# A change to a kernel

A Trainium2 kernel in raw Bass. Each change is traced through the code before it is run; then its result is given, and at the end why.

## The inputs

From the reference program:

~~~python
D_MODEL = 1024
BATCH = 1
SEQ = 128
DEPTH = 2
DEC_BATCH = 1
DEC_SEQ = 512
PAST_LEN = 128
GRID_W = 64
Q_BLOCK = 128
HEAD_DIM = 64
ROPE_BASE = 10000.0
EPS = 1e-6
NEG_INF = -1e30
A_HEADS = 4
A_QK = 32
A_V = 64
B_HEADS = 4
B_KV = 2
WINDOW = 128
C_HEADS = 4
C_KV = 2
D_HEADS = 4
D_Q_LORA = 256
D_KV_LORA = 128
D_NOPE = 64
D_ROPE = 32
D_V = 64
D_QK = D_NOPE + D_ROPE
N_BRANCH = 4
BRANCH_W = 256
PEER_HEADS = 8
PEER_KEYS = 128
PEER_EXPERTS = PEER_KEYS * PEER_KEYS
PEER_QDIM = 256
PEER_HALF = PEER_QDIM // 2
PEER_TOPK = 16
PEER_CHUNK = 128
IN_SIZES = (A_HEADS * 2 * A_QK, A_HEADS * 2 * A_QK, A_HEADS * A_V,
            B_HEADS * HEAD_DIM, B_KV * HEAD_DIM, B_KV * HEAD_DIM,
            C_HEADS * HEAD_DIM, C_KV * HEAD_DIM, C_KV * HEAD_DIM,
            D_Q_LORA, D_KV_LORA, D_ROPE, N_BRANCH * D_MODEL)
IN_COLS = sum(IN_SIZES)
kernel_name = 'hybrid_diffusion_prefix_trunk_step'
~~~

The reference program's inputs, by name, type and shape:

~~~text
x_prompt: float32 [1, 128, 1024]
x_sample: float32 [1, 512, 1024]
c: float32 [1, 1024]
cache_a_k: float32 [1, 2, 128, 4, 2, 32]
cache_a_v: float32 [1, 2, 128, 4, 64]
cache_b_k: float32 [1, 2, 128, 2, 64]
cache_b_v: float32 [1, 2, 128, 2, 64]
cache_c_k: float32 [1, 2, 128, 2, 64]
cache_c_v: float32 [1, 2, 128, 2, 64]
cache_d_ckv: float32 [1, 2, 128, 128]
cache_d_krope: float32 [1, 2, 128, 32]
c_ctx: float32 [1024]
ada_w: float32 [2, 1024, 6144]
ada_b: float32 [2, 6144]
norm1_g: float32 [2, 1024]
norm2_g: float32 [2, 1024]
w_in: float32 [2, 1024, 6304]
a_lam: float32 [2, 4, 32]
a_qk_g: float32 [2, 2, 32]
a_subln_g: float32 [2, 64]
b_sink: float32 [2, 4]
b_qk_g: float32 [2, 2, 64]
c_qk_g: float32 [2, 2, 64]
d_qnorm_g: float32 [2, 256]
d_kvnorm_g: float32 [2, 128]
w_d_qb: float32 [2, 256, 384]
w_d_kvb: float32 [2, 128, 512]
d_qk_g: float32 [2, 2, 96]
w_branch: float32 [2, 4, 256, 1024]
w_out: float32 [2, 1024, 1024]
peer_wq: float32 [2, 1024, 2048]
peer_subkeys: float32 [2, 8, 2, 128, 128]
peer_u: float32 [2, 16384, 1024]
peer_v: float32 [2, 16384, 1024]
~~~

## The kernel

This version passes the check below. Parts that the changes do not touch are left out, as marked.

~~~python
import math
from contextlib import ExitStack
import numpy as np
import concourse.bass as bass
from concourse import mybir
F32 = mybir.dt.float32
F32R = mybir.dt.float32r
U32 = mybir.dt.uint32
ALU = mybir.AluOpType
ACT = mybir.ActivationFunctionType
AX = mybir.AxisListType
P = 128
D = 1024
DC = D // P
DEPTH = 2
LAT, CTX, PAST = 512, 128, 128
TOK = LAT + CTX
KEYS = LAT + PAST + CTX
NEWK = LAT + PAST
TILES = TOK // P
# ... lines 21 to 24 left out
A_QK, HD, D_QK, D_NOPE, D_ROPE = 32, 64, 96, 64, 32
HEADS = 4
SCALE = {"A": A_QK ** -0.5, "B": HD ** -0.5, "C": HD ** -0.5, "D": D_QK ** -0.5}
PH, PK, TOPK = 8, 128, 16
SUB = 2 * PH
E1 = PK
AHEAD, BESIDE = 8, 4
# ... lines 32 to 48 stand in the diff
G_AQ, G_AK, G_BQ, G_BK, G_CQ, G_CK = range(128, 134)
G_QA, G_CKV, G_DQ, G_DK, G_SUB = 134, 136, 137, 138, 139
G_LAM, G_SINK, G_LINIT, G_LREST = 140, 268, 272, 273
G_ALL = 274
# ... lines 53 to 59 left out
        self.tensor, self.at, self.end = tensor, start, size
# ... lines 61 to 70 left out
EARLY = TILES * PER_TILE
LATE = E1 - EARLY
# ... lines 73 to 75 left out
def build(nc, xT, csT, consts, trig, vecs, ada, wfm, wv, wdq, wkv, wgate, wout, wq, subk, uT, vtab,
# ... lines 77 to 93 left out
    NBAR = 9
    with ExitStack() as ctx:
        def sb(name, shape, dt=F32):
            return ctx.enter_context(nc.sbuf_tensor(name, shape, dt))
        def sem(name):
            return ctx.enter_context(nc.semaphore(name))
        XT = sb("XT", [P, DC, TOK])
        HT = sb("HT", [P, DC, TOK])
        HR = sb("HR", [P, 2, DC, TOK], F32R)
        UR = sb("UR", [P, 2, 2, D], F32R)
        WR = sb("WR", [P, RING, SLOT])
        CN = sb("CN", [P, C_ALL])
        GN = sb("GN", [P, G_ALL])
        MD = sb("MD", [P, 96])
        CS = sb("CS", [P, 16])
# ... lines 109 to 114 left out
        HB = sb("HB", [P, 4, 2, TOK], F32R)
        GT = sb("GT", [P, 4, TOK])
        HW = sb("HW", [P, 4, TOK])
        PS = ctx.enter_context(nc.psum_tensor("PS", [P, 8, 512], F32))
        PF = PS[:, :, :].rearrange("p a b -> p (a b)")
        def bank(b, n=512, parts=P):
            return PF[0:parts, 512 * b:512 * b + n]
# ... lines 122 to 125 left out
        band = {"prev": CN[:, C_PREV:C_PREV + P], "next": CN[:, C_NEXT:C_NEXT + P]}
        iota = CN[:, C_IOTA:C_IOTA + P]
# ... lines 128 to 133 stand in the diff
        MX, NM_, SU, RC, ES = (SM[:, 104 + 8 * i:112 + 8 * i] for i in range(5))
        a = Arena(AR, 0, AF)
# ... lines 136 to 162 left out
        NSQ, NSTD, NRS = n_.take(DC, TOK), n_.take(TOK), n_.take(TOK)
# ... lines 164 to 176 left out
        AC = HT
        bar, layer_free = sem("phase_ends"), sem("layer_free")
        c_in, l_in, x_in = sem("consts_in"), sem("layer_in"), sem("x_in")
        w_in = [sem(f"weights_in{k}") for k in range(RING)]
        w_used = sem("weights_used")
        cs_ready, mod_copied, lam_sum, lam_exp = sem("cs_ready"), sem("mod_copied"), sem("lam_sum"), sem("lam_exp")
        cs_sig = sem("cs_sig")
        sq_ready, ss_ready, std_ready = sem("norm_squares"), sem("norm_sums"), sem("norm_std")
        pj_ready, y_ready, qs_ready, qstd_ready = sem("proj_ready"), sem("raw_ready"), sem("head_sums"), sem("head_std")
        yn_ready, rot_ready, t1_ready, rope_done = sem("normed"), sem("rotated"), sem("cos_part"), sem("rope_done")
        v_out = sem("v_out")
        st_out = sem("states_out")
        s_ready, nm_ready, exp_done, p_ready = sem("scores"), sem("neg_max"), sem("exp_done"), sem("probs")
        t_ready, pt_ready, pv_done, o_done = sem("probs_turned"), sem("probs_t_out"), sem("pv_done"), sem("heads_out")
        sub_sq, sub_ss, sub_std = sem("sub_squares"), sem("sub_sums"), sem("sub_std")
        g_ready, sg_ready, gm_free = sem("gate_ready"), sem("sigmoid_ready"), sem("gated")
        wo_done, q_done = sem("residual_added"), sem("peer_q_out")
        sc_ready, s_evac, cm_ready, ce_ready, tk_ready = (sem(n) for n in (
# ... lines 195 to 200 stand in the diff
        u_in = [sem(f"u_in{k}") for k in range(2)]
        v_in, g_in = [sem(f"v_in{k}") for k in range(2)], [sem(f"g_in{k}") for k in range(2)]
        u_used, ge_done, h_ready, o_ready, ac_done = (sem(n) for n in (
            "u_used", "gelu_done", "gated_gelu", "expert_sums", "expert_sums_added"))
        a_out, a_in = ([sem(f"{n}{k}") for k in range(2)] for n in ("activations_stored", "activations_in"))
        y_out = sem("y_out")
# ... lines 207 to 218 left out
        def phase_end(eng, l, n):
            eng.drain().then_inc(bar, 1)
            eng.wait_ge(bar, l * (4 * NBAR) + 4 * (n + 1))
            settled(eng)
# ... lines 223 to 228 left out
        def _(sp):
            sp.dma_start(CN[:, :], consts).then_inc(c_in, 16)
            sp.dma_start(CS[:, :], csT).then_inc(c_in, 16)
            sp.dma_start(XT[:, :, :], xT).then_inc(x_in, 16)
            def load(l, n, dst, src):
                sp.wait_ge(w_used, l * BLOCKS + (n + 1))
                sp.dma_start(dst, src).then_inc(w_in[n % RING], 16)
# ... lines 236 to 256 stand in the diff
                        sp.dma_start(WR[:, k, 0:SLOT], wgate[l, i * RING + k]).then_inc(w_in[k], 16)
                for n in range(N_WOUT):
                    load(l, B_WOUT + n, WR[:, (B_WOUT + n) % RING, 0:D], wout[l, n])
                for n in range(N_WQ):
                    if n == RING:
                        sp.wait_ge(bar, l * (4 * NBAR) + 4 * 6)
                        sp.dma_start(SK[:, :, :], subk[l]).then_inc(l_in, 16)
                    load(l, B_WQ + n, WR[:, (B_WQ + n) % RING, 0:D], wq[l, n])
                def load_u(i, step, n):
                    sp.wait_ge(u_split, l * E1 + i * step + (n + 1))
# ... lines 267 to 278 left out
                def late(i, first, last):
                    for k in range(4):
                        if not last or k < 2:
                            load_u(i, 4, first + EARLY + k + 2)
                        if k == 0:
                            sp.wait_ge(bar, l * (4 * NBAR) + 4 * 8)
                        if k % 2 == 0:
                            sp.wait_ge(o_ready, l * (4 * E1) + i * 16 + (4 * first + 4 * k + 8))
                            sp.dma_start(GT[:, k:k + 2, :], pair(gates, i, k, first + EARLY)).then_inc(g_in[k // 2], 16)
                        load_v(i, first + k, first + EARLY + k)
                with sp.Fori(0, LATE // 4 - 1) as i:
                    late(i, 0, False)
                late(0, LATE - 4, True)
# ... lines 292 to 298 stand in the diff
            sp.wait_ge(layer_free, DEPTH + 1)
            sp.dma_start(yT, XT[:, :, :]).then_inc(y_out, 16)
            sp.wait_ge(y_out, 16)
            sp.wait_ge(st_out, 48 * DEPTH)
        @block.tensor
        def _(pe):
            for _ in range(RING):
                pe.nop().then_inc(w_used, 1)
# ... lines 307 to 322 left out
            def halves(l, n):
                m = SPLIT_NO[n]
                pe.wait_ge(split, l * N_SPLIT + (m + 1))
                return lambda w, c: UR[:, m % 2, w, c * P:(c + 1) * P]
            def of_h(h, c, lo, hi):
# ... lines 328 to 334 stand in the diff
                    pe.wait_ge(sq_ready, l * (2 * DC) + (which * DC + c + 1))
                    last = both(cols(0), ones, lambda lo, hi: NSQ[:, c, lo:hi], c == 0, c == DC - 1)
                last.then_inc(ss_ready, 1)
            def project(l, n):
# ... lines 339 to 342 left out
                if kind == "dq":
# ... lines 344 to 350 left out
                    last.then_inc(w_used if j == HEADS - 1 else pj_ready, 1)
                elif kind == "dk":
                    w = weights(l, B_KV)
                    both(cols(base, D_QK), w[:, j * D_QK:(j + 1) * D_QK], lambda lo, hi: KT[:, 4, lo:hi], True, False, KEYS)
                    both(cols(base, D_QK), sel_kr, lambda lo, hi: KR[0:D_ROPE, lo:hi], False, True, KEYS).then_inc(pj_ready, 1)
# ... lines 356 to 361 stand in the diff
                kind, _ = items[n]
                if n not in norm_no:
# ... lines 364 to 404 left out
            def scores(l, u):
                br, j, t, hh = units[u]
                h = 2 * j + hh
                for g in maps_of[u]:
# ... lines 409 to 416 left out
                    else:
                        rows = slice(64 * (h // 2), 64 * (h // 2) + 64)
                        b = 2 if br == "B" else 4
                        q, k = QT[rows, b + h % 2, qcols(t)], KT[rows, 2 if br == "B" else 3, :]
                    at = 1024 * (g % 2)
                    for lo, hi in key_spans(br, t):
# ... lines 423 to 433 stand in the diff
            def weigh(l, u):
                br, j, t, hh = units[u]
# ... lines 436 to 444 left out
                out = PF[64 * hh:64 * hh + 64, 3072 + 512 * (u // 2 % 2):3072 + 512 * (u // 2 % 2) + P]
                for i, kt in enumerate(tiles):
                    last = pe.matmul(out, v(kt), PT[:, u % 2, P * i:P * i + P], start=i == 0, stop=i == len(tiles) - 1)
                last.then_inc(pv_done, 1)
# ... lines 449 to 464 stand in the diff
                    if s == N_FM:
                        values(l)
# ... lines 467 to 474 left out
                d_values(l)
                phase_end(pe, l, 1)
                for s in range(NU + 3):
# ... lines 478 to 484 stand in the diff
                for j in range(2):
                    pe.wait_ge(sub_sq, l * 2 + (j + 1))
                    both(cols(1024 * j), grp64, lambda lo, hi: HSQ[:, j, lo:hi], True, True).then_inc(sub_ss, 1)
# ... lines 488 to 494 stand in the diff
                            last = split_product(cols(1024 * (k % 2)), lambda w, c: UR[:, (SPLIT_NO[B_GATE] + k) % 2, w, c * P:(c + 1) * P],
                                                 c, c == 0, c == DC - 1, of_h, TWO)
                        last.then_inc(g_ready, 1)
# ... lines 498 to 500 left out
                        last.then_inc(w_used, 1)
                pe.wait_ge(gm_free, l * N_GATE + (N_GATE + 2))
                for n in range(N_WOUT):
# ... lines 504 to 509 left out
                    last.then_inc(w_used, 1)
                phase_end(pe, l, 4)
                norm(l, 1)
                phase_end(pe, l, 5)
                for n in range(N_WQ):
                    part = halves(l, B_WQ + n)
# ... lines 516 to 521 stand in the diff
                pe.wait_ge(l_in, l * 96 + 96)
                for t in range(TILES):
# ... lines 524 to 529 left out
                def u_chunk(i, step, n, c):
                    if c == 0:
                        pe.wait_ge(u_split, l * E1 + i * step + (n + 3))
                        pe.wait_ge(ge_done, l * E1 + i * step + (n + 1))
                    last = split_product(cols(1024 * (n % 2)), lambda w, c: UR[:, n % 2, w, c * P:(c + 1) * P],
                                         c, c == 0, c == DC - 1, of_h, TWO)
# ... lines 536 to 549 stand in the diff
                            pe.wait_ge(hot_ready, l * (32 * TILES) + i * BATCHES + (32 * t + m + 1))
                            pe.wait_ge(g_evac, l * (32 * TILES) + i * BATCHES + (32 * t + m + 1))
                            for k in range(4):
                                last = pe.matmul(bank(5 + b)[:, P * k:P * k + P], HOT[:, b, 2 * k, :], HOT[:, b, 2 * k + 1, :],
# ... lines 554 to 578 left out
        def _(act):
# ... lines 580 to 585 left out
            nc.scalar.activation(SM[:, 144:160], CS[:, :], ACT.Sigmoid).then_inc(cs_sig, 1)
            act.wait_ge(x_in, 16)
            def norm(l, which):
                for c in range(DC):
# ... lines 590 to 595 stand in the diff
                kind, j = items[n]
                base = 1024 * (n % 2)
                if n < N_FM or (kind, j) == ("dq", HEADS - 1):
                    used(l, B_FM + n if n < N_FM else B_DQ)
                else:
                    act.wait_ge(pj_ready, l * (2 * HEADS - 1) + (j + 1 if kind == "dq" else HEADS + j))
                if kind == "kr":
                    nc.scalar.copy(KR[0:D_ROPE, 0:LAT], PF[0:D_ROPE, base:base + LAT])
                    nc.scalar.copy(KR[0:D_ROPE, NEWK:KEYS], PF[0:D_ROPE, base + LAT:base + TOK]).then_inc(y_ready, 1)
# ... lines 605 to 615 left out
            def std(l, n):
# ... lines 617 to 624 left out
                nc.scalar.activation(STD[0:parts, n % 2, 0:w], PF[0:parts, 2048:2048 + w], ACT.Sqrt, bias=eps[0:parts],
                                     scale=1.0 / size).then_inc(qstd_ready, 1)
            def exps(l, u):
# ... lines 628 to 630 left out
                for g in maps_of[u]:
# ... lines 632 to 637 left out
                    nc.scalar.activation(PB[:, u % 3, maps[g][1], 0:n], PF[:, 1024 * (g % 2):1024 * (g % 2) + n], ACT.Exp,
                                         bias=NM_[:, s], scale=SCALE[br], accum_out=SU[:, s]).then_inc(exp_done, 1)
            def turned(l, u):
# ... lines 641 to 645 left out
                nc.scalar.copy(PT[:, u % 2, 0:n], PF[:, 2048:2048 + n]).then_inc(pt_ready, 1)
            def heads(l, g):
                br, j, t, _ = units[2 * g]
                act.wait_ge(pv_done, l * NU + (2 * g + 2))
                nc.scalar.copy(OUT[:, 2 * "ABCD".index(br) + j, qcols(t)], bank(6 + g % 2, P)).then_inc(o_done, 1)
            def sigmoid(l, i, k):
                act.wait_ge(g_ready, l * N_GATE + i * 4 + (k + 1))
                act.wait_ge(gm_free, l * N_GATE + i * 4 + (k + 1))
# ... lines 654 to 660 stand in the diff
                nc.scalar.copy(UR[:, m % 2, 0, :], WR[:, n % RING, 0:D]).then_inc(hi_ready, 1)
            with act.Fori(0, DEPTH) as l:
# ... lines 663 to 671 stand in the diff
                    if s == N_FM:
                        for n in range(2, N_V):
                            high(l, B_V + n)
                        used(l, B_V + N_V - 1)
                        for t in range(TILES):
                            nc.scalar.copy(VT[:, t if t < 4 else 5, :], bank(t if t < 4 else 7)).then_inc(v_out, 1)
# ... lines 678 to 688 left out
                for s in range(NU + 4):
                    if s < NU:
                        exps(l, s)
                    if 2 <= s < NU + 2:
# ... lines 693 to 698 stand in the diff
                for j in range(2):
                    act.wait_ge(sub_ss, l * 2 + (j + 1))
                    nc.scalar.activation(HSTD[:, j, :], PF[:, 1024 * j:1024 * j + TOK], ACT.Sqrt, bias=eps,
                                         scale=1.0 / HD).then_inc(sub_std, 1)
# ... lines 703 to 716 stand in the diff
                        sigmoid(l, i, k)
                for k in range(4):
# ... lines 719 to 729 stand in the diff
                        high(l, B_WQ + n + 2)
                    nc.scalar.copy(PQ[:, n, :], PF[:, 1024 * (n % 4):1024 * (n % 4) + TOK]).then_inc(q_done, 1)
                def high_u(i, step, n):
                    act.wait_ge(u_in[n % 2], l * (8 * E1) + i * (8 * step) + 16 * (n // 2 + 1))
                    act.wait_ge(u_used, l * E1 + i * step + (n + 1))
                    nc.scalar.copy(UR[:, n % 2, 0, :], WR[:, n % 2, 0:D]).then_inc(uh_ready, 1)
                def gelu(dst, i, step, n):
                    act.wait_ge(u_used, l * E1 + i * step + (n + 3))
                    nc.scalar.activation(dst, PF[:, 1024 * (n % 2):1024 * (n % 2) + TOK], ACT.Gelu).then_inc(ge_done, 1)
                def early(i, n):
                    high_u(i, 2, n + 2)
                    act.wait_ge(a_out[n % 2], l * (8 * EARLY) + i * 16 + 16 * (n // 2 + 1))
                    gelu(AS[:, n % 2, :], i, 2, n)
                    act.wait_ge(ge_done, l * E1 + i * 2 + (n + 3))
                    act.dma_start(early_rows[i * 2 + n], AS[:, n % 2, :]).then_inc(a_out[n % 2], 16)
                high_u(0, 0, 0)
                high_u(0, 0, 1)
                for t in range(TILES):
# ... lines 748 to 750 left out
                    nc.scalar.copy(SS[:, t % 2, :], PF[:, 0:2048]).then_inc(s_evac, 1)
# ... lines 752 to 755 left out
                    settled(act)
                phase_end(act, l, 6)
# ... lines 758 to 774 stand in the diff
                        for m in range(BATCHES):
                            act.wait_ge(gmm_done, l * (32 * TILES) + i * BATCHES + (32 * t + m + 3))
                            nc.scalar.copy(GB[:, :, bass.ds(i * HALF + 4 * m, 4)],
                                           bank(5 + m % 2).rearrange("p (t e) -> p e t", t=4)).then_inc(g_evac, 1)
# ... lines 779 to 808 left out
        def _(dve):
# ... lines 810 to 813 left out
            for _ in range(2):
                dve.nop().then_inc(gm_free, 1)
                dve.nop().then_inc(ac_done, 1)
            dve.wait_ge(c_in, 32)
            dve.wait_ge(cs_sig, 1)
            nc.vector.tensor_tensor(CS[:, :], CS[:, :], SM[:, 144:160], ALU.mult).then_inc(cs_ready, 1)
            dve.wait_ge(x_in, 16)
            def norm(l, which):
# ... lines 822 to 840 stand in the diff
                        "ckv": lambda: KT[:, 4, :], "qa": lambda: QA[:, j, :],
                        "dq": lambda: DQ[0:D_QK, j, :], "dk": lambda: DK[0:D_QK, j, :]}[kind]()
            def head_norm(l, n):
# ... lines 844 to 847 left out
                gcol = {"aq": G_AQ, "ak": G_AK, "bq": G_BQ, "bk": G_BK, "cq": G_CQ, "ck": G_CK, "qa": G_QA + 1,
# ... lines 849 to 874 left out
            def maxima(l, u):
                br, j, t, hh = units[u]
                for g in maps_of[u]:
                    s = slice(g % 8, g % 8 + 1)
                    n = P * len(key_tiles(br, t))
                    at = 1024 * (g % 2)
# ... lines 881 to 932 left out
            with dve.Fori(0, DEPTH) as l:
# ... lines 934 to 937 left out
                nc.vector.tensor_tensor(GSUB, GN[:, G_SUB:G_SUB + 1], GN[:, G_LREST:G_LREST + 1], ALU.mult)
                dve.drain()
                nc.vector.reduce_sum(LAMS, lamp, AX.X).then_inc(lam_sum, 1)
                dve.wait_ge(lam_exp, l + 1)
# ... lines 942 to 959 stand in the diff
                        head_norm(l, s - 1)
                    if s >= 2:
                        rope(l, s - 2)
                phase_end(dve, l, 1)
                for s in range(NU + 1):
                    if s < NU:
                        maxima(l, s)
# ... lines 967 to 972 stand in the diff
                    dve.drain()
                    nc.vector.scalar_tensor_tensor(OUT[:, j, :], OUT[:, j, :], GSUB, HRS[:, j, :], ALU.mult, ALU.mult)
                phase_end(dve, l, 3)
                with dve.Fori(0, DC) as i:
                    for k in range(4):
                        dve.wait_ge(sg_ready, l * N_GATE + i * 4 + (k + 1))
                        dve.wait_ge(w_used, l * BLOCKS + i * 4 + (RING + B_GATE + k + 1))
# ... lines 980 to 982 left out
                        else:
                            nc.vector.tensor_tensor(GM[:, k % 2, :], SG[:, k % 2, :], br, ALU.mult)
                            dve.drain()
                            nc.vector.tensor_tensor(YS[:, i, :], YS[:, i, :], GM[:, k % 2, :], ALU.add).then_inc(gm_free, 1)
                for n in range(N_WOUT):
                    dve.wait_ge(w_used, l * BLOCKS + (RING + B_WOUT + n + 1))
                    for g, (lo, hi) in enumerate(((0, LAT), (LAT, TOK))):
                        last = nc.vector.scalar_tensor_tensor(XT[:, n, lo:hi], PF[:, 1024 * (n % 2) + lo:1024 * (n % 2) + hi],
                                                              MD4[:, 2, n, g:g + 1], XT[:, n, lo:hi], ALU.mult, ALU.add)
                    last.then_inc(wo_done, 1)
# ... lines 993 to 998 stand in the diff
                c1, c2 = (x.rearrange("p (h k) -> p h k", h=PH) for x in (S1, S2))
# ... lines 1000 to 1048 left out
                def gate_and_add(i, m0, activations):
                    for k in range(4):
                        activations(i, k)
                        if k % 2 == 0:
                            dve.wait_ge(g_in[k // 2], l * (4 * E1) + i * 16 + (4 * m0 + 16))
                        nc.vector.tensor_tensor(HW[:, k, :], HW[:, k, :], GT[:, k, :], ALU.mult)
                        dve.drain()
                        if k % 2 == 0:
                            dve.wait_ge(o_ready, l * (4 * E1) + i * 16 + (4 * (m0 + k) + 8))
                        nc.vector.tensor_copy(HB[:, k, 0, :], HW[:, k, :])
                        dve.drain()
                        nc.vector.tensor_tensor(HB[:, k, 1, :], HW[:, k, :], HB[:, k, 0, :].bitcast(F32), ALU.subtract).then_inc(h_ready, 1)
                    for half in range(2):
                        dve.drain()
                        for d in range(DC):
                            dve.wait_ge(o_ready, l * (4 * E1) + i * 16 + (4 * m0 + 16 + 8 * half + d + 1))
                            nc.vector.tensor_tensor(AC[:, d, :], AC[:, d, :], PF[:, 2048 + 1024 * (d % 2):2048 + 1024 * (d % 2) + TOK],
# ... lines 1066 to 1078 stand in the diff
                        nc.vector.scalar_tensor_tensor(XT[:, c, lo:hi], AC[:, c, lo:hi], MD4[:, 5, c, g:g + 1],
                                                       XT[:, c, lo:hi], ALU.mult, ALU.add)
                phase_end(dve, l, 8)
                dve.drain().then_inc(layer_free, 1)
        @block.gpsimd
        def _(pool):
# ... lines 1085 to 1088 left out
            def low(dst, src, high, sem_):
                nc.gpsimd.tensor_tensor(dst, src, high.bitcast(F32), ALU.subtract).then_inc(sem_, 1)
            def low_block(l, n):
                m = SPLIT_NO[n]
# ... lines 1093 to 1099 stand in the diff
                    r = rope_no[n]
                    parts = D_QK if kind in ("dq", "dk") else P
                    tab = {"a": 0, "b": 1, "c": 1, "d": 2}[kind[0]]
                    pool.wait_ge(yn_ready, l * NN + (norm_no[n] + 1))
                    if r >= 2:
# ... lines 1105 to 1112 stand in the diff
                    if s == N_FM:
                        for n in range(2, N_V):
# ... lines 1115 to 1130 stand in the diff
                    low(UR[:, n % 2, 1, :], WR[:, n % 2, 0:D], UR[:, n % 2, 0, :], u_split)
                def low_v(i, m):
                    pool.wait_ge(vh_ready, l * E1 + i * 4 + (m + 1))
                    low(VR[:, m % 4, 1, :], WR[:, 2 + m % 2, 0:D], VR[:, m % 4, 0, :], v_split)
# ... lines 1135 to 1204 left out
def kernel(**inputs):
# ... lines 1206 to 1217 left out
    ada, wfm, wv, wdq, wkv, wgate, wout, wq, vecs, subk = ([] for _ in range(10))
# ... lines 1219 to 1263 left out
    ins = dict(xT=xT, csT=csT, consts=make_consts(), trig=make_trig(), vecs=np.stack(vecs), ada=np.stack(ada),
               wfm=np.stack(wfm), wv=np.stack(wv), wdq=np.stack(wdq), wkv=np.stack(wkv), wgate=np.stack(wgate),
# ... lines 1266 to 1287 left out
~~~

## The check

Each version is built for the chip and then run in the instruction-level simulator with its race detector on. The run must end, and the outputs must be finite and agree with the reference within bounds. A version can fail by a data race, a semaphore race, a deadlock, NaN or inf, wrong values, a read of memory that it has not written, or a refusal by the build. The simulator fills memory that was never written with NaN and refuses most reads of bytes that still belong to an earlier tile.

## Change 1, to the kernel above

~~~diff
--- before.py
+++ after.py
@@ -32,17 +32,22 @@
 PER_TILE = AHEAD + BESIDE
 RING = 4
 SLOT = 1280
-N_ADA, N_FM, N_V, N_GATE, N_WOUT, N_WQ = 48, 14, 4, 32, 8, 16
-B_FM = N_ADA
+N_ADA1, N_ADA2, N_FM, N_V, N_GATE, N_WOUT, N_WQ = 16, 32, 14, 4, 32, 8, 16
+N_ADA = N_ADA1 + N_ADA2
+B_FM = N_ADA1
 B_V = B_FM + N_FM
 B_DQ = B_V + N_V
 B_KV = B_DQ + 1
-B_GATE = B_KV + 1
+B_ADA2 = B_KV + 1
+B_GATE = B_ADA2 + N_ADA2
 B_WOUT = B_GATE + N_GATE
 B_WQ = B_WOUT + N_WOUT
 BLOCKS = B_WQ + N_WQ
-assert BLOCKS % RING == 0 and B_GATE % RING == 0
-PER_SLOT = BLOCKS // RING
+assert BLOCKS % RING == 0 and B_GATE % RING == 0 and B_ADA2 % RING == 0
+def loads(n):
+    pairs = sum(m % RING == n % RING for m in [*range(N_ADA1), *range(B_ADA2, B_GATE)] if m < n)
+    return n // RING - (pairs if n % 2 else 0)
+PER_SLOT = [loads(BLOCKS + k) for k in range(RING)]
 SPLIT_NO = {n: i for i, n in enumerate([*range(B_FM, B_DQ), *range(B_GATE, B_WOUT), *range(B_WQ, BLOCKS)])}
 N_SPLIT = len(SPLIT_NO)
 G_ADAB, G_N1, G_N2 = 0, 96, 112
@@ -128,6 +133,7 @@
         sel_kr = CN[0:D_ROPE, C_SEL:C_SEL + D_QK]
         iota16 = CN[:, C_I16:C_I16 + 16]
         eps = CN[:, C_EPS:C_EPS + 1]
+        MOD2 = PF[:, 2560 + 256:2560 + 256 + 2 * N_ADA2]
         MD4 = MD[:, :].rearrange("p (w c g) -> p w c g", w=6, c=DC)
         SC = SM[:, 0:32].rearrange("p (n c g) -> p n c g", n=2, c=DC)
         LAMP, LAMS, LAME, NLAM, GSUB = SM[:, 32:96], SM[:, 96:98], SM[:, 98:100], SM[:, 100:101], SM[:, 101:102]
@@ -195,6 +201,7 @@
             "sub_scores", "sub_scores_out", "chosen_minus_max", "chosen_exp", "choice_ready"))
         tr_ready, ewt_ready, hot_ready, gmm_done, g_evac, gd_out = (sem(n) for n in (
             "choice_turned", "choice_t_out", "one_hots", "gates_spread", "gates_copied", "gates_stored"))
+        ht_ready, hs_ready, hh_ready, hr_ready = sem("h_scaled"), sem("h_shifted"), sem("h_high"), sem("h_parts")
         hi_ready, split = sem("high_parts"), sem("blocks_split")
         ss_out, ss_in = [sem(f"sub_scores_stored{k}") for k in range(2)], sem("sub_scores_in")
         uh_ready, vh_ready, u_split, v_split = (sem(n) for n in ("u_high", "v_high", "u_split", "v_split"))
@@ -236,21 +243,29 @@
             with sp.Fori(0, DEPTH) as l:
                 sp.wait_ge(layer_free, l + 1)
                 sp.dma_start(GN[:, :], vecs[l]).then_inc(l_in, 16)
-                with sp.Fori(0, N_ADA // RING) as i:
-                    for k in range(RING):
-                        sp.wait_ge(w_used, l * BLOCKS + i * RING + (k + 1))
-                        sp.dma_start(WR[:, k, 0:D], ada[l, i * RING + k]).then_inc(w_in[k], 16)
-                sp.wait_ge(bar, l * (4 * NBAR) + 4)
+                def load_ada(i, k, first, at):
+                    sp.wait_ge(w_used, l * BLOCKS + i * RING + (at + k + 2))
+                    sp.dma_start(WR[:, k:k + 2, 0:D], ada[l, bass.ds(i * RING + (first + k), 2)].rearrange("a b t -> b a t")
+                                 ).then_inc(w_in[k], 16)
+                with sp.Fori(0, N_ADA1 // RING) as i:
+                    for k in (0, 2):
+                        load_ada(i, k, 0, 0)
+                for n in range(RING):
+                    load(l, B_FM + n, WR[:, (B_FM + n) % RING, 0:D], wfm[l, n])
+                sp.wait_ge(hr_ready, l * (2 * DC) + DC)
                 sp.dma_start(TG[:, :, :], trig).then_inc(l_in, 16)
                 sp.dma_start(KT[:, :, LAT:NEWK], cache_k[l]).then_inc(l_in, 16)
                 sp.dma_start(KR[0:D_ROPE, LAT:NEWK], cache_kr[l]).then_inc(l_in, 16)
                 sp.dma_start(VT[:, 4, :], cache_v[l]).then_inc(l_in, 16)
-                for n in range(N_FM):
+                for n in range(RING, N_FM):
                     load(l, B_FM + n, WR[:, (B_FM + n) % RING, 0:D], wfm[l, n])
                 for n in range(N_V):
                     load(l, B_V + n, WR[:, (B_V + n) % RING, 0:D], wv[l, n])
                 load(l, B_DQ, WR[:, B_DQ % RING, 0:2 * HEADS * D_QK], wdq[l])
                 load(l, B_KV, WR[:, B_KV % RING, 0:HEADS * (D_QK + HD)], wkv[l])
+                with sp.Fori(0, N_ADA2 // RING) as i:
+                    for k in (0, 2):
+                        load_ada(i, k, N_ADA1, B_ADA2)
                 with sp.Fori(0, N_GATE // RING) as i:
                     for k in range(RING):
                         sp.wait_ge(w_used, l * BLOCKS + i * RING + (B_GATE + k + 1))
@@ -292,7 +307,7 @@
                 with sp.Fori(0, EARLY // 4) as i:
                     for k in range(4):
                         if k % 2 == 0:
-                            sp.wait_ge(o_ready, l * (4 * E1) + i * 16 + (4 * LATE + 4 * k + 8))
+                            sp.wait_ge(h_ready, l * E1 + i * 4 + (LATE + k + 2))
                             sp.dma_start(GT[:, k:k + 2, :], pair(gates, i, k, 0)).then_inc(g_in[k // 2], 16)
                             sp.dma_start(HW[:, k:k + 2, :], pair(early_rows, i, k, 0)).then_inc(a_in[k // 2], 16)
                         load_v(i, LATE + k, k)
@@ -328,7 +343,7 @@
                 return HR[:, h, c, lo:hi]
             TWO = ((0, 512), (512, TOK))
             def weights(l, n):
-                pe.wait_ge(w_in[n % RING], l * (16 * PER_SLOT) + 16 * (n // RING + 1))
+                pe.wait_ge(w_in[n % RING], l * (16 * PER_SLOT[n % RING]) + 16 * (loads(n) + 1))
                 return WR[:, n % RING, :]
             def norm(l, which):
                 for c in range(DC):
@@ -356,6 +371,8 @@
                 else:
                     part = halves(l, B_FM + n)
                     for c in range(DC):
+                        if n == 0:
+                            pe.wait_ge(hr_ready, l * (2 * DC) + (c + 1))
                         last = split_product(cols(base), part, c, c == 0, c == DC - 1, of_h, TWO)
                     last.then_inc(w_used, 1)
             def head_sums(l, n):
@@ -423,11 +440,14 @@
                         last = pe.matmul(PF[:, at:at + hi - lo], q, k[:, lo:hi], start=True, stop=True)
                         at += hi - lo
                     last.then_inc(s_ready, 1)
-            def turn(l, u):
+            def turn(l, u, modulation):
                 br, j, t, hh = units[u]
                 pe.wait_ge(p_ready, l * NU + (u + 1))
                 if u >= 1:
                     pe.wait_ge(pt_ready, l * NU + u)
+                if u % 2 == 0 and 0 <= u // 2 - 1 < N_ADA2:
+                    n = u // 2 - 1
+                    modulation(n // RING, n % RING, B_ADA2, MOD2[:, 2 * RING * (n // RING):2 * RING * (n // RING + 1)])
                 for i in range(len(key_tiles(br, t))):
                     last = pe.transpose(PF[:, 2048 + P * i:2048 + P * i + P], PB[:, u % 3, 0, P * i:P * i + P], ident)
                 last.then_inc(t_ready, 1)
@@ -449,16 +469,19 @@
             pe.wait_ge(c_in, 32)
             pe.wait_ge(cs_ready, 1)
             with pe.Fori(0, DEPTH) as l:
+                def modulation(i, k, at, out):
+                    if k % 2 == 0:
+                        pe.wait_ge(w_in[k], l * (16 * PER_SLOT[k]) + i * 16 + 16 * (at // RING + 1))
+                    if k == 0 and at == 0:
+                        pe.wait_ge(mod_copied, l * (N_ADA1 // RING) + i + 1)
+                    for c in range(DC):
+                        last = pe.matmul(out[:, 2 * k:2 * k + 2], WR[:, k, c * P:(c + 1) * P], CS[:, 2 * c:2 * c + 2],
+                                         start=c == 0, stop=c == DC - 1)
+                    last.then_inc(w_used, 1)
                 norm(l, 0)
-                with pe.Fori(0, N_ADA // RING) as i:
+                with pe.Fori(0, N_ADA1 // RING) as i:
                     for k in range(RING):
-                        pe.wait_ge(w_in[k], l * (16 * PER_SLOT) + i * 16 + 16)
-                        if k == 0:
-                            pe.wait_ge(mod_copied, l * (N_ADA // RING) + i + 1)
-                        for c in range(DC):
-                            last = pe.matmul(bank(7, 8)[:, 2 * k:2 * k + 2], WR[:, k, c * P:(c + 1) * P], CS[:, 2 * c:2 * c + 2],
-                                             start=c == 0, stop=c == DC - 1)
-                        last.then_inc(w_used, 1)
+                        modulation(i, k, 0, bank(7, 8))
                 phase_end(pe, l, 0)
                 pe.wait_ge(l_in, l * 96 + 80)
                 for s in range(NI + 2):
@@ -478,7 +501,7 @@
                     if s < NU:
                         scores(l, s)
                     if 2 <= s < NU + 2:
-                        turn(l, s - 2)
+                        turn(l, s - 2, modulation)
                     if s >= 3:
                         weigh(l, s - 3)
                 phase_end(pe, l, 2)
@@ -488,7 +511,7 @@
                 phase_end(pe, l, 3)
                 with pe.Fori(0, DC) as i:
                     for k in range(4):
-                        pe.wait_ge(w_in[k], l * (16 * PER_SLOT) + i * 16 + 16 * (B_GATE // RING + 1))
+                        pe.wait_ge(w_in[k], l * (16 * PER_SLOT[k]) + i * 16 + 16 * (loads(B_GATE + k) + 1))
                         pe.wait_ge(gm_free, l * N_GATE + i * 4 + (k + 1))
                         pe.wait_ge(split, l * N_SPLIT + i * 4 + (SPLIT_NO[B_GATE] + k + 1))
                         for c in range(DC):
@@ -516,6 +539,8 @@
                     if n >= 4:
                         pe.wait_ge(q_done, l * N_WQ + (n - 3))
                     for c in range(DC):
+                        if n == 0:
+                            pe.wait_ge(hr_ready, l * (2 * DC) + (DC + c + 1))
                         last = split_product(cols(1024 * (n % 4)), part, c, c == 0, c == DC - 1, of_h, TWO)
                     last.then_inc(w_used, 1)
                 pe.wait_ge(q_done, l * N_WQ + N_WQ)
@@ -536,14 +561,18 @@
                     if c == DC - 1:
                         last.then_inc(u_used, 1)
                 for t in range(TILES):
-                    with pe.Fori(0, AHEAD // 2) as i:
+                    with pe.Fori(0, AHEAD // 2 - 1) as i:
                         for k in range(2):
                             for c in range(DC):
                                 u_chunk(i, 2, PER_TILE * t + k, c)
+                    for c in range(DC):
+                        u_chunk(0, 0, PER_TILE * t + AHEAD - 2, c)
                     pe.wait_ge(tk_ready, l * TILES + (t + 1))
                     for i in range(3):
                         last = pe.transpose(PF[:, 2048 + P * i:2048 + P * i + P], EW[:, i, :], ident)
                     last.then_inc(tr_ready, 1)
+                    for c in range(DC):
+                        u_chunk(0, 0, PER_TILE * t + AHEAD - 1, c)
                     with pe.Fori(0, 2) as i:
                         for m in range(BATCHES):
                             b = m % 2
@@ -590,6 +619,17 @@
                     nc.scalar.activation(NSQ[:, c, :], XT[:, c, :], ACT.Square).then_inc(sq_ready, 1)
                 act.wait_ge(ss_ready, l * 2 + (which + 1))
                 nc.scalar.activation(NSTD, PF[:, 0:TOK], ACT.Sqrt, bias=eps, scale=1.0 / D).then_inc(std_ready, 1)
+            def high_h(l, which):
+                for c in range(DC + 1):
+                    if c < DC:
+                        act.wait_ge(ht_ready, l * (2 * DC) + (which * DC + c + 1))
+                        for g, span in enumerate((slice(0, LAT), slice(LAT, TOK))):
+                            last = nc.scalar.activation(HT[:, c, span], HT[:, c, span], ACT.Identity, bias=MD4[:, 3 * which, c, g:g + 1],
+                                                        scale=1.0)
+                        last.then_inc(hs_ready, 1)
+                    if c >= 1:
+                        act.wait_ge(hs_ready, l * (2 * DC) + (which * DC + c))
+                        nc.scalar.copy(HR[:, 0, c - 1, :], HT[:, c - 1, :]).then_inc(hh_ready, 1)
             def used(l, n):
                 act.wait_ge(w_used, l * BLOCKS + (RING + n + 1))
             def raw(l, n):
@@ -654,7 +694,7 @@
                 nc.scalar.activation(SG[:, k % 2, :], PF[:, 1024 * (k % 2):1024 * (k % 2) + TOK], ACT.Sigmoid).then_inc(sg_ready, 1)
             def high(l, n):
                 m = SPLIT_NO[n]
-                act.wait_ge(w_in[n % RING], l * (16 * PER_SLOT) + 16 * (n // RING + 1))
+                act.wait_ge(w_in[n % RING], l * (16 * PER_SLOT[n % RING]) + 16 * (loads(n) + 1))
                 before = [x for x in SPLIT_NO if SPLIT_NO[x] == m - 2]
                 if before:
                     used(l, before[0])
@@ -663,9 +703,10 @@
                 norm(l, 0)
                 act.wait_ge(lam_sum, l + 1)
                 nc.scalar.activation(LAME, LAMS, ACT.Exp).then_inc(lam_exp, 1)
-                phase_end(act, l, 0)
                 high(l, B_FM)
                 high(l, B_FM + 1)
+                phase_end(act, l, 0)
+                high_h(l, 0)
                 for s in range(NI + 1):
                     if s < N_FM:
                         high(l, B_FM + s + 2)
@@ -693,6 +734,14 @@
                         turned(l, s - 2)
                     if s >= 4 and (s - 4) % 2 == 1:
                         heads(l, (s - 4) // 2)
+                def high_gate(i, k):
+                    m = SPLIT_NO[B_GATE] + k
+                    act.wait_ge(w_in[k % 4], l * (16 * PER_SLOT[k % 4]) + i * 16 + 16 * (loads(B_GATE + k) + 1))
+                    if k >= 2:
+                        act.wait_ge(g_ready, l * N_GATE + i * 4 + (k - 1))
+                    nc.scalar.copy(UR[:, m % 2, 0, :], WR[:, k % 4, 0:D]).then_inc(hi_ready, 1)
+                for k in range(2):
+                    high_gate(0, k)
                 phase_end(act, l, 2)
                 for j in range(2):
                     nc.scalar.activation(HSQ[:, j, :], OUT[:, j, :], ACT.Square).then_inc(sub_sq, 1)
@@ -703,14 +752,6 @@
                 act.wait_ge(st_out, l * 48 + 48)
                 settled(act)
                 phase_end(act, l, 3)
-                def high_gate(i, k):
-                    m = SPLIT_NO[B_GATE] + k
-                    act.wait_ge(w_in[k % 4], l * (16 * PER_SLOT) + i * 16 + 16 * (B_GATE // RING + k // 4 + 1))
-                    if k >= 2:
-                        act.wait_ge(g_ready, l * N_GATE + i * 4 + (k - 1))
-                    nc.scalar.copy(UR[:, m % 2, 0, :], WR[:, k % 4, 0:D]).then_inc(hi_ready, 1)
-                for k in range(2):
-                    high_gate(0, k)
                 with act.Fori(0, DC - 1) as i:
                     for k in range(4):
                         high_gate(i, k + 2)
@@ -719,11 +760,12 @@
                     if k < 2:
                         high_gate(DC - 1, k + 2)
                     sigmoid(l, DC - 1, k)
+                for n in range(2):
+                    high(l, B_WQ + n)
                 phase_end(act, l, 4)
                 norm(l, 1)
                 phase_end(act, l, 5)
-                for n in range(2):
-                    high(l, B_WQ + n)
+                high_h(l, 1)
                 for n in range(N_WQ):
                     used(l, B_WQ + n)
                     if n + 2 < N_WQ:
@@ -758,17 +800,18 @@
                 act.dma_start(S1, sub_rows[0]).then_inc(ss_in, 16)
                 for t in range(TILES):
                     n0 = PER_TILE * t
-                    with act.Fori(0, AHEAD // 2 - 1) as i:
+                    with act.Fori(0, AHEAD // 2 - 2) as i:
                         for k in range(2):
                             early(i, n0 + k)
                     act.wait_ge(cm_ready, l * TILES + (t + 1))
                     nc.scalar.activation(CE, CM, ACT.Exp).then_inc(ce_ready, 1)
-                    for k in range(AHEAD - 2, AHEAD):
+                    for k in range(AHEAD - 4, AHEAD - 1):
                         early(0, n0 + k)
                     act.wait_ge(tr_ready, l * TILES + (t + 1))
                     nc.scalar.copy(EWT.rearrange("p a b -> p (a b)"), PF[:, 2048:2048 + 3 * P]).then_inc(ewt_ready, 1)
                     if t + 1 < TILES:
                         act.dma_start(S1, sub_rows[t + 1]).then_inc(ss_in, 16)
+                    early(0, n0 + AHEAD - 1)
                     if t >= 1:
                         act.wait_ge(gd_out, l * (16 * TILES) + 16 * t)
                     with act.Fori(0, 2) as i:
@@ -822,19 +865,12 @@
                 dve.wait_ge(std_ready, l * 2 + (which + 1))
                 nc.vector.reciprocal(NRS, NSTD)
                 dve.drain()
-                for c in range(DC):
-                    nc.vector.tensor_tensor(HT[:, c, :], XT[:, c, :], NRS, ALU.mult)
-                dve.drain()
+            def scaled(l, which):
                 for c in range(DC):
                     for g, span in enumerate((slice(0, LAT), slice(LAT, TOK))):
-                        nc.vector.tensor_scalar(HT[:, c, span], HT[:, c, span], SC[:, which, c, g:g + 1],
-                                                MD4[:, 3 * which, c, g:g + 1], ALU.mult, ALU.add)
-                dve.drain()
-                for c in range(DC):
-                    nc.vector.tensor_copy(HR[:, 0, c, :], HT[:, c, :])
-                dve.drain()
-                for c in range(DC):
-                    nc.vector.tensor_tensor(HR[:, 1, c, :], HT[:, c, :], HR[:, 0, c, :].bitcast(F32), ALU.subtract)
+                        last = nc.vector.scalar_tensor_tensor(HT[:, c, span], XT[:, c, span], SC[:, which, c, g:g + 1], NRS[:, span],
+                                                              ALU.mult, ALU.mult)
+                    last.then_inc(ht_ready, 1)
             def target(kind, j):
                 return {"aq": lambda: QT[:, j, :], "bq": lambda: QT[:, 2 + j, :], "cq": lambda: QT[:, 4 + j, :],
                         "ak": lambda: KT[:, j, :], "bk": lambda: KT[:, 2, :], "ck": lambda: KT[:, 3, :],
@@ -942,18 +978,20 @@
                 nc.vector.tensor_tensor(NLAM, LAME[:, 1:2], LAME[:, 0:1], ALU.subtract)
                 dve.drain()
                 nc.vector.tensor_tensor(NLAM, NLAM, GN[:, G_LINIT:G_LINIT + 1], ALU.subtract)
-                with dve.Fori(0, N_ADA // RING) as i:
+                with dve.Fori(0, N_ADA1 // RING) as i:
                     dve.wait_ge(w_used, l * BLOCKS + i * RING + 2 * RING)
                     nc.vector.tensor_copy(MD[:, bass.ds(i * 8, 8)], bank(7, 8)).then_inc(mod_copied, 1)
-                dve.drain()
-                nc.vector.tensor_tensor(MD[:, :], MD[:, :], GN[:, G_ADAB:G_ADAB + 96], ALU.add)
-                dve.drain()
-                for which, gcol in enumerate((G_N1, G_N2)):
+                def finish_modulation(lo, hi, which, gcol):
+                    dve.drain()
+                    nc.vector.tensor_tensor(MD[:, lo:hi], MD[:, lo:hi], GN[:, G_ADAB + lo:G_ADAB + hi], ALU.add)
+                    dve.drain()
                     gain = GN[:, gcol:gcol + 16].rearrange("p (c g) -> p c g", c=DC)
                     nc.vector.scalar_tensor_tensor(SC[:, which], MD4[:, 3 * which + 1], 1.0, gain, ALU.add, ALU.mult)
+                finish_modulation(0, 2 * N_ADA1, 0, G_N1)
                 dve.drain()
                 norm(l, 0)
                 phase_end(dve, l, 0)
+                scaled(l, 0)
                 dve.wait_ge(l_in, l * 96 + 80)
                 for s in range(1, NI + 2):
                     if s <= NI:
@@ -967,6 +1005,8 @@
                     if s >= 1:
                         normalise(l, s - 1)
                 phase_end(dve, l, 2)
+                nc.vector.tensor_copy(MD[:, 2 * N_ADA1:2 * N_ADA], MOD2)
+                finish_modulation(2 * N_ADA1, 2 * N_ADA, 1, G_N2)
                 for j in range(2):
                     dve.wait_ge(sub_std, l * 2 + (j + 1))
                     nc.vector.reciprocal(HRS[:, j, :], HSTD[:, j, :])
@@ -993,6 +1033,7 @@
                 phase_end(dve, l, 4)
                 norm(l, 1)
                 phase_end(dve, l, 5)
+                scaled(l, 1)
                 phase_end(dve, l, 6)
                 I1U, CIU, CAU, CBU = (x.bitcast(U32) for x in (I1, CI, CA, CB))
                 s1, s2 = (x.rearrange("p (b k) -> p b k", b=SUB) for x in (S1, S2))
@@ -1066,13 +1107,36 @@
                                                     ALU.add).then_inc(ac_done, 1)
                 def gelu_done(i, k):
                     dve.wait_ge(ge_done, l * E1 + i * 4 + (EARLY + k + 3))
-                def loaded(i, k):
-                    if k % 2 == 0:
-                        dve.wait_ge(a_in[k // 2], l * (4 * EARLY) + i * 16 + 16)
+                def gate_step(i, k, step):
+                    if step == 0:
+                        dve.wait_ge(a_in[k // 2 % 2], l * (4 * EARLY) + i * 16 + (16 * (k // 4) + 16))
+                        dve.wait_ge(g_in[k // 2 % 2], l * (4 * E1) + i * 16 + (4 * LATE + 16 * (k // 4) + 16))
+                    e = k % 4 + step // 3
+                    if step % 3 == 0:
+                        nc.vector.tensor_tensor(HW[:, e, :], HW[:, e, :], GT[:, e, :], ALU.mult)
+                        return
+                    dve.drain()
+                    if step % 3 == 1:
+                        nc.vector.tensor_copy(HB[:, e, 0, :], HW[:, e, :])
+                    else:
+                        nc.vector.tensor_tensor(HB[:, e, 1, :], HW[:, e, :], HB[:, e, 0, :].bitcast(F32), ALU.subtract).then_inc(h_ready, 1)
+                def add_sums(i, k, gate_next):
+                    dve.drain()
+                    for d in range(DC):
+                        dve.wait_ge(o_ready, l * (4 * E1) + i * 16 + (4 * LATE + 16 + 4 * k + d + 1))
+                        nc.vector.tensor_tensor(AC[:, d, :], AC[:, d, :], PF[:, 2048 + 1024 * (d % 2):2048 + 1024 * (d % 2) + TOK],
+                                                ALU.add).then_inc(ac_done, 1)
+                        if gate_next and d >= 2:
+                            gate_step(i, k + 2, d - 2)
                 with dve.Fori(0, LATE // 4) as i:
                     gate_and_add(i, 0, gelu_done)
-                with dve.Fori(0, EARLY // 4) as i:
-                    gate_and_add(i, LATE, loaded)
+                for step in range(6):
+                    gate_step(0, 0, step)
+                with dve.Fori(0, EARLY // 4 - 1) as i:
+                    add_sums(i, 0, True)
+                    add_sums(i, 2, True)
+                add_sums(EARLY // 4 - 1, 0, True)
+                add_sums(EARLY // 4 - 1, 2, False)
                 dve.drain()
                 for c in range(DC):
                     for g, (lo, hi) in enumerate(((0, LAT), (LAT, TOK))):
@@ -1093,7 +1157,14 @@
                 pool.wait_ge(hi_ready, l * N_SPLIT + (m + 1))
                 low(UR[:, m % 2, 1, :], WR[:, n % RING, 0:D], UR[:, m % 2, 0, :], split)
             with pool.Fori(0, DEPTH) as l:
+                def low_h(which):
+                    for c in range(DC):
+                        pool.wait_ge(hh_ready, l * (2 * DC) + (which * DC + c + 1))
+                        low(HR[:, 1, c, :], HT[:, c, :], HR[:, 0, c, :], hr_ready)
+                low_block(l, B_FM)
+                low_block(l, B_FM + 1)
                 phase_end(pool, l, 0)
+                low_h(0)
                 pool.wait_ge(l_in, l * 96 + 80)
                 def cos_part(n):
                     kind, _ = items[n]
@@ -1105,8 +1176,6 @@
                         pool.wait_ge(rope_done, l * NR + (r - 1))
                     nc.gpsimd.tensor_tensor(T1[0:parts, r % 2, :], YN[0:parts, r % 2, :], TG[0:parts, 2 * tab, :],
                                             ALU.mult).then_inc(t1_ready, 1)
-                low_block(l, B_FM)
-                low_block(l, B_FM + 1)
                 for s in range(NI + 2):
                     if s < N_FM:
                         low_block(l, B_FM + s + 2)
@@ -1115,16 +1184,26 @@
                             low_block(l, B_V + n)
                     if s - 2 in rope_no:
                         cos_part(s - 2)
-                for n in range(1, 4):
-                    phase_end(pool, l, n)
-                with pool.Fori(0, DC) as i:
+                phase_end(pool, l, 1)
+                def low_gate(i, k):
+                    m = SPLIT_NO[B_GATE] + k
+                    pool.wait_ge(hi_ready, l * N_SPLIT + i * 4 + (m + 1))
+                    low(UR[:, m % 2, 1, :], WR[:, k % 4, 0:D], UR[:, m % 2, 0, :], split)
+                for k in range(2):
+                    low_gate(0, k)
+                phase_end(pool, l, 2)
+                phase_end(pool, l, 3)
+                with pool.Fori(0, DC - 1) as i:
                     for k in range(4):
-                        m = SPLIT_NO[B_GATE] + k
-                        pool.wait_ge(hi_ready, l * N_SPLIT + i * 4 + (m + 1))
-                        low(UR[:, m % 2, 1, :], WR[:, k, 0:D], UR[:, m % 2, 0, :], split)
+                        low_gate(i, k + 2)
+                for k in range(2):
+                    low_gate(DC - 1, k + 2)
+                for n in range(2):
+                    low_block(l, B_WQ + n)
                 phase_end(pool, l, 4)
                 phase_end(pool, l, 5)
-                for n in range(N_WQ):
+                low_h(1)
+                for n in range(2, N_WQ):
                     low_block(l, B_WQ + n)
                 def low_u(i, step, n):
                     pool.wait_ge(uh_ready, l * E1 + i * step + (n + 1))
~~~

### Trace

1. Hunks in order.
 - Constants: ada splits into 16 + 32 blocks; `loads`, `PER_SLOT` list.
 - `MOD2`: PF columns 2816..2879, in bank 5. New semaphores `ht/hs/hh/hr_ready`.
 - SP: paired ada loads, four FM loads moved up, trig/cache loads behind `hr_ready`, ada2 loads before the gates, early GT/HW loads behind `h_ready`.
 - PE: modulation moves partly into `turn`; per-chunk `hr_ready` waits; u-chunk 7 moves after the choice transposes.
 - ACT: `high_h`, early `high`/`high_gate` calls, new order of `early`.
 - DVE: `scaled` after the phase end, `finish_modulation`, `gate_step`/`add_sums`.
 - Pool: `low_h`, `low_gate`, earlier low blocks.

2. Block numbers: B_FM 16, B_V 30, B_DQ 34, B_KV 35, B_ADA2 36, B_GATE 68, B_WOUT 100, B_WQ 108, BLOCKS 124. The three asserted values divide by 4. A pair load increments only `w_in[0]` or `w_in[2]`. Per layer, slot 0 gets 31 increments, and slot 1 gets 31-(4+8)=19. `loads(124)`=31 and `loads(125)`=31-12=19. For gates, `loads(68)`=17 and `loads(69)`=17-12=5. Ada2 waits `16*(36//4+1)`=160, and `loads(36)+1`=10 agrees. Counts close.

3. Can a pair load overwrite a slot in use? It waits `w_used >= i*RING+(at+k+2)`. With four initial increments, ada2's k=2 waits 40, so 36 blocks are used and block 35 (KV) is finished; the later of the two old owners is covered. The source is rows `i*4+first+k`, two of them, giving [128,2,1024] on each side. Odd k in `modulation` has no wait, but k-1 on the same queue waited for the same DMA's full 16. Closed.

4. Modulation in `turn`: u=2 gives n=0, and u=64 gives n=31. `units` entries are (br,j,t,hh), with four branches, j in 0..1 (from `2*index+j`) and hh in 0..1. Over five tiles that is 80, so all 32 run; the list itself is left out, but 80 is consistent with KEYS and TOK.

5. Is there a conflict in bank 5? Transposes of five key tiles fill 2048..2687, so MOD2 at 2816 is disjoint but shares bank 5. ACT's `turned` reads up to 2687. Before modulation, `pe.wait_ge(pt_ready, l * NU + u)` shows that copy u-1 is done, and copy u waits for `t_ready`, after the transposes. So no ACT read runs beside these matmuls. Scores use banks 0-3, `weigh` 6 and 7. The Trainium skill's PSUM page says a first-matmul flag clears bits over the bank, not data. Each pair's eight matmuls are consecutive, so no open group is lost. DVE reads MOD2 after phase 2, while PE next writes 0..639 and 1024..1663. Closed.

6. MD columns: N_ADA1=16 gives columns 0..31, w=0 and 1, all that SC[0] and the first shift need. Columns 32..95 come in phase 3, before `MD4[:,2]` is read in phase 4 and `MD4[:,3]`/`[:,5]` later. The copy is followed by the drain that opens `finish_modulation`. `mod_copied` now counts 4 per layer on both sides. GN is reloaded only after `layer_free`. Fine.

7. h chain, which=0: DVE increments `ht_ready` per c; ACT adds the shift in place, increments `hs_ready`, waits for it and copies to HR[0] (`hh_ready`); Pool subtracts into HR[1] (`hr_ready`); PE waits `c+1`. For c=0: 1,1,1,1; for c=7: 8 everywhere; layer total 16, matching `2*DC`. `high_h` runs nine trips, the last only copying chunk 7. Operands: one scalar, SBUF tensors, Pool without PSUM. HT as AC is touched only past phase 6, after Pool's drain. HR's old readers (gates, or u chunks) are behind phase ends. Closed.

8. NRS is now read after the phase end. In phase 0 the trig/cache DMAs wait `hr_ready` at 8, which implies every `scaled` read. `raw` writes follow the product of item 0, which waited for all eight. For which=1, `SK` is still loaded on `bar ... 4 * 6`, the end of phase 5, while `scaled(l,1)` reads NRS afterwards. Do SK and NRS overlap? Their arena lines are left out. NSQ takes 5120 floats and NSTD 640, so NRS is at offset 5760..6399 from its arena start. PQ takes 16*640=10240. From a common start, SK placed after PQ misses NRS; SK placed first, at about 16*128=2048 floats, also misses it. An overlap is not shown. PQ's first write follows all `hr_ready`.

9. Could the early `high` calls deadlock? FM blocks 16 and 17 need blocks 12 and 13 used, which is phase 0 PE work; PE waits on `mod_copied`, DVE on `lam_exp`, and ACT gives `lam_exp` before `high`. SP then waits `hr_ready`, produced without `l_in`; PE alone stands at `l_in`, harmlessly. WQ 0 and 1 need blocks 104 and 105 (wout 4 and 5), evacuated by DVE, and SP issues them before its phase wait. Their UR slots wait on gate blocks 98 and 99. Gates 0 and 1 need blocks 64 and 65, PE work of phase 2. No cycle.

10. Gate splits: ACT and Pool each do 2+7*4+2=32. `low_gate(0,2)` waits m+1=21 and reads WR slot 2, as `high_gate` does. Pool's WQ loop starts at 2. Matches.

11. Tile loop: PE does chunks 0-5, 6, transposes, 7. ACT does 0-3, CE, 4-6, EWT copy, 7. `early(6)` needs chunk 6, issued before `tk_ready`; chunk 6 needs gelu 4, after CE, which needs only DVE. Chunk 7 needs gelu 5 and split 7, both before ACT's `tr_ready` wait. EWT reads bank 4 while chunk 7 writes banks 2-3. Closed.

12. Final expert groups: EARLY=60, LATE=68. SP waits `h_ready >= LATE+4i+k+2`. First trip: 70, with 68 real increments by then. This works only with four initial ones; the DVE preamble is left out. Sister counters have one per slot (`gm_free` 2), HW has four slots, and with four initial increments k=0 means experts 0 and 1 of the previous group are finished. Exact fit.

13. HB reuse: `add_sums(i,0)` writes HB[2..3], whose old readers were awaited at d=7 of `add_sums(i-1,2)`. `add_sums(i,2)` writes HB[0..1], awaited in `add_sums(i,0)`. Before the first group, `gate_and_add` awaited both halves. Gate steps run at d=2..7, six steps; k=4 maps to slot 0 with +32, the next group's DMA. At i=13 it asks a_in[0] for 13*16+32=240, the full total. Group 14 follows outside the loop. Drains separate the dependent steps and each AC pass.

14. Does PE start half 0 with only experts 0 and 1 gated? Its lines are left out; `o_ready` rises by eight per pair, and the old waits freed HB pair by pair, so a wait per pair is consistent. A wait for four would hang at `add_sums(0,0)`, but nothing printed shows one.

15. Weighing: no printed line carries a fault. The riskiest new access is MOD2 in the transposes' bank, closed by `pe.wait_ge(pt_ready, l * NU + u)`. Residual risks are the unseen SK placement, the unseen `h_ready` start and PE's wait per pair. The forecast is a pass.

Verdict before the run: it passes the check (chance of passing: 80 in 100).

### Result

The version passed the check.

## Why change 1 passed

A near version failed with a data race:

~~~text
PsumBankConflict: PSUM bank conflict (core 0): PE WRITE(PS) and the earlier Activation READ(PS) both use PSUM bank 5, partitions 0-31, and nothing orders them: the earlier instruction is Activation instruction #138 and engine PE is only synchronized with Activation instructions through #137.
Prior Instruction I-9258 : ACT TensorCopy wait:S[probs_turned]>=R[Activation_tmp_9255] out=[dt.float32@AR_set+24448:[[25300, 128], [1, 640]]] in=[dt.float32@PS_set+2048:[[4096, 128], [1, 640]]]  update:S[probs_t_out]++1
[cut]
~~~

From that version to this one (the hunks that bear on the fault; 2 others are left out):

~~~diff
--- before.py
+++ after.py
@@ -441,9 +441,12 @@
                         at += hi - lo
                     last.then_inc(s_ready, 1)
-            def turn(l, u):
+            def turn(l, u, modulation):
                 br, j, t, hh = units[u]
                 pe.wait_ge(p_ready, l * NU + (u + 1))
                 if u >= 1:
                     pe.wait_ge(pt_ready, l * NU + u)
+                if u % 2 == 0 and 0 <= u // 2 - 1 < N_ADA2:
+                    n = u // 2 - 1
+                    modulation(n // RING, n % RING, B_ADA2, MOD2[:, 2 * RING * (n // RING):2 * RING * (n // RING + 1)])
                 for i in range(len(key_tiles(br, t))):
                     last = pe.transpose(PF[:, 2048 + P * i:2048 + P * i + P], PB[:, u % 3, 0, P * i:P * i + P], ident)
@@ -498,8 +501,6 @@
                     if s < NU:
                         scores(l, s)
-                    if s % 2 == 0 and 0 <= (s - 4) // 2 < N_ADA2:
-                        modulation((s - 4) // 2 // RING, (s - 4) // 2 % RING, B_ADA2, MOD2)
                     if 2 <= s < NU + 2:
-                        turn(l, s - 2)
+                        turn(l, s - 2, modulation)
                     if s >= 3:
                         weigh(l, s - 3)
@@ -1004,11 +1005,7 @@
                     if s >= 1:
                         normalise(l, s - 1)
-                    if s >= 12 and (s - 12) % 8 == 0 and (s - 12) // 8 < N_ADA2 // RING:
-                        g = (s - 12) // 8
-                        dve.wait_ge(w_used, l * BLOCKS + (RING + B_ADA2 + RING * (g + 1)))
-                        at = 2 * (N_ADA1 + RING * g)
-                        nc.vector.tensor_copy(MD[:, at:at + 8], MOD2).then_inc(mod_copied, 1)
+                phase_end(dve, l, 2)
+                nc.vector.tensor_copy(MD[:, 2 * N_ADA1:2 * N_ADA], MOD2)
                 finish_modulation(2 * N_ADA1, 2 * N_ADA, 1, G_N2)
-                phase_end(dve, l, 2)
                 for j in range(2):
                     dve.wait_ge(sub_std, l * 2 + (j + 1))
~~~

The riskiest place is the new modulation matmuls, which write `MOD2` (columns 2816 to 2879) in bank 5, the bank `turned` reads. The bytes never overlap: the read in the message takes 640 columns from 2048, to 2687. The bank is what counts. The message and the Trainium skill's PSUM page agree that two engines may not touch one bank and quadrant unordered, disjoint columns included.

The near version called `modulation(...)` in the step loop before `turn(l, s - 2)`. At that point the last wait on `pt_ready` covers one copy fewer. The copy of turn `s - 3` could still be reading bank 5. That is Activation #138, with PE synchronized only through #137.

In the passing version the call stands inside `turn`, below `pe.wait_ge(pt_ready, l * NU + u)`. Copy u-1 has then finished, and copy u cannot start before `t_ready`, which follows the transposes. No ACT read of bank 5 is left open.

The near version also had DVE copy `MOD2` inside the normalise loop, in the same bank the transposes write. The message does not name that pair. Here the copy follows `phase_end(dve, l, 2)`, when PE next writes banks 0 to 3. The simulator shows no conflict; a chip was not run.

The trace in hindsight. The forecast was right. Step 5 decided it: it took the bank, not the bytes, as the unit and closed on the `pt_ready` wait.
Step 9 is false in "PE alone stands at l_in": DVE after `scaled(l, 0)` and Pool after `low_h(0)` wait for `l_in` too. None of the three holds back `hr_ready`, so its conclusion stands.
Step 12 is false in "works only with four initial ones": two would meet the first wait, 68 + 2 = 70.
Step 8 on where SK lies, step 12 on the initial `h_ready` and step 14 on PE's wait per pair rested on left-out lines. The pass settles that no race or hang arises there in the simulator, not the exact values. The conclusions of the other steps stand.

To carry over. When matmuls are slotted into a PSUM bank that another engine reads, even at unused columns, check that the wait for that engine's latest read of the bank stands before them on PE, and that its next read waits for work after them.
